# A change to a kernel

A Trainium2 kernel in raw Bass. Each change is traced through the code before it is run; then its result is given, and at the end why.

## The inputs

From the reference program:

~~~python
D_MODEL = 2048
BATCH = 1
SEQ = 256
DEPTH = 1
CTX_LEN = 256
GRID_W = 64
MIX_WIDTH = D_MODEL
MLSTM_HEAD_DIM = 128
MLSTM_HEADS = (MIX_WIDTH // 2) // MLSTM_HEAD_DIM
MLSTM_WIDTH = MLSTM_HEADS * MLSTM_HEAD_DIM
MLSTM_CHUNK = 128
DIFF_V_DIM = 128
DIFF_QK_DIM = DIFF_V_DIM // 2
DIFF_HEADS = (MIX_WIDTH - MLSTM_WIDTH) // DIFF_V_DIM
DIFF_WIDTH = DIFF_HEADS * DIFF_V_DIM
ROPE_FREQS = DIFF_QK_DIM // 4
ROPE_BASE = 10000.0
Q_BLOCK = 128
D_FF = 5632
CONV_W = 3
N_MOD = 6
EPS = 1e-6
OFF_MQ = 0
OFF_MK = MLSTM_WIDTH
OFF_MV = 2 * MLSTM_WIDTH
OFF_MO = 3 * MLSTM_WIDTH
OFF_MG = 4 * MLSTM_WIDTH
OFF_DQ = OFF_MG + 4 * MLSTM_HEADS
OFF_DK = OFF_DQ + DIFF_HEADS * 2 * DIFF_QK_DIM
OFF_DV = OFF_DK + DIFF_HEADS * 2 * DIFF_QK_DIM
IN_COLS = OFF_DV + DIFF_WIDTH
DEPTH_2 = 2
ROPE_THETA = 10000.0
GQA_HEADS = 8
GQA_KV_HEADS = 2
GQA_GROUP = GQA_HEADS // GQA_KV_HEADS
GQA_HEAD_DIM = 128
GQA_WIDTH = GQA_HEADS * GQA_HEAD_DIM
MLA_HEADS = 8
MLA_NOPE_DIM = 128
MLA_ROPE_DIM = 64
def setup_inputs(seed=0):
    out = dict(first_inputs(seed))
    for name, value in second_inputs(seed + 1).items():
        if name != "x":
            out[name + "_2"] = value
    return out
def setup_inputs(seed=0):
    import zlib
    import numpy as np
    out = dict(_drawn_inputs(seed))
    spreads = {}
    factors = {'g_pre_mix': 4.003,
     'g_post_mix': 3.4,
     'conv_qk_b': 8.0,
     'g_mlstm': 6.493,
     'lambda_q1': 8.0,
     'lambda_k1': 2.952,
     'lambda_q2': 2.944,
     'g_diff': 4.935,
     'g_pre_ffn': 2.818,
     'g_post_ffn': 3.78,
     'conv_ffn_b': 7.447,
     'ctx_2': 4.299,
     'b_ada_2': 8.0,
     'norm_g_2': 8.0,
     'q_gain_2': 8.0,
     'k_gain_2': 8.0,
     'cq_gain_2': 8.0,
     'ckv_gain_2': 8.0,
     'w_uq_2': 3.735,
     'final_g_2': 2.911}
    for name, (base, spread) in spreads.items():
        noise = np.random.default_rng([zlib.crc32(name.encode()), seed]).standard_normal(out[name].shape)
        drawn = base * np.exp(spread * noise) if base else spread * noise
        out[name] = __import__('jax').numpy.asarray(drawn.astype(out[name].dtype))
    for name, factor in factors.items():
        out[name] = (out[name] * factor).astype(out[name].dtype)
    return out
~~~

## The kernel

This version passes the check below. Parts that the changes do not touch are left out, as marked.

~~~python
import math
from contextlib import ExitStack
import numpy as np
import concourse.bass as bass
from concourse import mybir
F32 = mybir.dt.float32
F32R = mybir.dt.float32r
I32 = mybir.dt.int32
ACT = mybir.ActivationFunctionType
ALU = mybir.AluOpType
AX_X = mybir.AxisListType.X
P = 128
D = 2048
KT = D // P
LAT_TILES = (0, 1)
ALL_TILES = (0, 1, 2, 3)
CTX_TILES = (2, 3)
TOK = 4 * P
HEADS = 8
HD = 128
# ... lines 21 to 25 left out
UNIT_K = 2
UNIT_W = 512
FMA_W = 1024
RAW_SLOTS = 7
SPLIT_SLOTS = 4
# ... lines 31 to 36 left out
C_IDENT, C_TRIU, C_TRIL = 0, 128, 256
# ... lines 38 to 75 left out
class Group:
    def __init__(self, kind, w, ktiles, col, width, tiles, lhs, act, dve, pe=None, pool=None, store=None):
        self.kind, self.w, self.ktiles, self.col, self.width = kind, w, ktiles, col, width
        self.tiles, self.lhs = tiles, lhs
# ... lines 80 to 89 left out
        self.bank = 0
        self.number = None
        self.leave_after = LEAVE_AFTER
# ... lines 93 to 98 stand in the diff
    if g.leave_units is None:
        return min(at + g.leave_after, len(steps))
    mains = [i for i, (m, _) in enumerate(steps) if i > at and m.kind != "F"]
# ... lines 102 to 117 left out
        end = len(steps)
# ... lines 119 to 133 left out
def build(nc, A):
    ctx = ExitStack()
    with ctx:
        def sem(name):
            return ctx.enter_context(nc.semaphore(name))
        BASE = 16512
        KB = 1024
# ... lines 141 to 145 left out
        def place(name, shape, at, dt=F32):
            return nc.alloc_sbuf_tensor_at(name, shape, dt, offset=at)
        banks = [ctx.enter_context(nc.psum_tensor(f"bank{i}", [P, 512], F32)) for i in range(8)]
# ... lines 149 to 161 left out
        tiny = small("tiny", 128)
# ... lines 163 to 165 left out
        ident = cst[:, C_IDENT:C_IDENT + P]
# ... lines 167 to 169 left out
        pick = [cst[:, C_E3 + 1:C_E3 + 3], cst[:, C_E3:C_E3 + 2]]
# ... lines 171 to 174 left out
        raw = [place(f"raw{i}", [P, UNIT_K * UNIT_W], R0 + 4 * KB * i) for i in range(RAW_SLOTS)]
        w_hi = [place(f"w_hi{i}", [P, UNIT_K * UNIT_W], R0 + 4 * KB * (RAW_SLOTS + i), F32R) for i in range(SPLIT_SLOTS)]
        w_lo = [place(f"w_lo{i}", [P, UNIT_K * UNIT_W], R0 + 4 * KB * (RAW_SLOTS + SPLIT_SLOTS + i), F32R) for i in range(SPLIT_SLOTS)]
        raw_landed = [sem(f"raw_landed{i}") for i in range(RAW_SLOTS)]
# ... lines 179 to 181 left out
        evac_act = sem("evac_act")
        evac_dve = sem("evac_dve")
# ... lines 184 to 195 left out
        aux_landed = sem("aux_landed")
# ... lines 197 to 217 left out
        lat_hi = sem("lat_hi")
        lat_lo = sem("lat_lo")
# ... lines 220 to 238 left out
        t_dve = sem("t_dve")
        t_pool = sem("t_pool")
# ... lines 241 to 246 stand in the diff
        a_probs = sem("a_probs")
        a_tr = sem("a_tr")
        a_trcopy = sem("a_trcopy")
        a_pv = sem("a_pv")
        a_out = sem("a_out")
# ... lines 252 to 265 left out
        def chain(eng, who, ins):
            counts[who] += 1
            ins.then_inc(order[who], 1)
            eng.wait_ge(order[who], counts[who])
        x_spill = nc.dram_tensor("x_spill", [2 * P, D], F32, kind="Internal").ap()
# ... lines 271 to 275 left out
        def stage(early=None, ready=None, fill=0, **engines):
            stage_count[0] += 1
# ... lines 278 to 287 stand in the diff
                    g.fmas.append(counted["fma"])
                    slot_free.append((fma_done, counted["fma"]))
# ... lines 290 to 366 left out
        def head_norms(dve, parts, stats, scratch, after=None):
# ... lines 368 to 494 left out
        stage(early={"act": s0_act_loads}, pool=s0_pool, pe=s0_pe, act=s0_act, dve=s0_dve)
# ... lines 496 to 512 left out
                    def act(e, g, i=i):
                        if i >= 2:
                            e.wait_ge(mod_out, i - 1)
                        e.activation(mrow[i % 2][0:4, :], banks[g.bank][0:4, :], ACT.Copy).then_inc(row_ready, 1)
# ... lines 517 to 525 left out
                    def dve(e, g, i=i, vec=vec, q=q):
                        e.wait_ge(mod_out, i + 1)
                        e.tensor_copy(modv[:, vec, 4 * q:4 * q + 4, :],
                                      banks[g.bank + 1][:, 8 * (i % 2):8 * (i % 2) + 8].rearrange("p (k c) -> p k c", c=2)
                                      ).then_inc(mod_evac_dve, 1)
# ... lines 531 to 536 left out
        def sum_groups(w, b, pair, blk, vec=None, both=0, row=None, gain=None):
            out = []
            for half in range(D // FMA_W):
# ... lines 540 to 546 left out
                turned = max(acc_used[a] for a in mine)
# ... lines 548 to 552 left out
                def pool(e, mine=mine, turned=turned, zeroed=zeroed, col=col, row0=row0, half=half):
                    if turned:
                        e.wait_ge(sum_out, turned)
# ... lines 556 to 560 left out
                def prefill(e, row0=row0, half=half):
                    if row0:
                        e.wait_ge(rows_stored, 16 * row0)
                    if gain is not None:
                        for h in range(2):
                            e.dma_start(row_out[32 * h:32 * h + 1, :],
                                        gain[FMA_W * half + 512 * h:FMA_W * half + 512 * h + 512].rearrange("(o d) -> o d", o=1)
# ... lines 568 to 574 stand in the diff
                    else:
                        e.wait_ge(fma_done, g.fmas[j - 1])
# ... lines 577 to 580 left out
                def pe(e, g, mine=mine):
                    e.wait_ge(fma_done, g.fmas[-1])
                    e.wait_ge(evac_act, g.banks_from.number + 1)
                    e.wait_ge(evac_dve, g.banks_from.number + 1)
# ... lines 585 to 636 left out
        n_seen = {"k": KT, "x": 4, "sq": 1, "res": 0}
# ... lines 638 to 642 left out
        def norm_join(group0, X, nt, dg, tmp, hi, lo, gain, v_shift, v_scale, pre, late):
# ... lines 644 to 699 left out
            def hooks(steps):
                def parts(at):
# ... lines 702 to 714 left out
        def turn_piece(X, tiles, k, hi, lo, scale):
            n = n_seen["lat"] = n_seen.get("lat", 0) + 1
            w = P * len(tiles)
            def pe(e, bank):
                e.wait_ge(lat_lo, n - 1)
                for t in range(len(tiles)):
                    mm = e.transpose(bank[:, P * t:P * t + P], X[:, t, P * k:P * k + P], ident)
                mm.then_inc(lat_tr, 1)
            def act(e, bank):
                e.wait_ge(lat_tr, n)
                e.activation(hi[:, k, 0:w], bank[:, 0:w], ACT.Copy, scale=vecT[:, scale + k:scale + k + 1]).then_inc(lat_hi, 1)
            def dve(e, bank):
                e.wait_ge(lat_hi, n)
# ... lines 728 to 746 stand in the diff
            n_seen["cat"] += KT
            nt = len(tiles)
            b0 = 4 - 4 * (counted["main"] % 2)
# ... lines 750 to 763 left out
                def act(e):
                    for i in (2 * q, 2 * q + 1):
                        e.wait_ge(cat_tr, base + i + 1)
                        e.activation(hi[:, 2 * order[q] + i % 2, 0:w], banks[b0 + i % 4][:, 0:w], ACT.Copy).then_inc(cat_hi_done, 1)
# ... lines 768 to 788 left out
            def turned(e):
                e.wait_ge(cat_tr, base + KT)
            return hooks, ready, turned
        def act_copies(dst, func=ACT.Copy):
            def act(e, g):
                for j, t in enumerate(g.tiles):
                    if j % 2 == 0:
                        last = e.activation(dst(t), banks[g.bank + j][:, 0:g.width], func)
                last.then_inc(evac_act, 1)
            return act
        def dve_copies(dst):
            def dve(e, g):
                for j, t in enumerate(g.tiles):
                    if j % 2 == 1:
                        last = e.tensor_copy(dst(t), banks[g.bank + j][:, 0:g.width])
                last.then_inc(evac_dve, 1)
            return dve
        def proj(w, ktiles, col, width, tiles, lhs, dst):
            return Group("A", w, ktiles, col, width, tiles, lhs, act_copies(dst), dve_copies(dst))
        def proj_act(w, ktiles, col, width, tiles, lhs, dst):
            def act(e, g):
                for j, t in enumerate(g.tiles):
                    last = e.activation(dst(t), banks[g.bank + j][:, 0:g.width], ACT.Copy)
                last.then_inc(evac_act, 1)
            def dve(e, g):
# ... lines 814 to 820 stand in the diff
            N = len(items)
            ib, hb, kb = a_items[0], a_heads[0], a_kheads[0]
            a_items[0] += N
# ... lines 824 to 826 left out
            keys = nk * P
# ... lines 828 to 831 left out
            if C == 2:
                q_bank, k_bank, scores_banks, turned, products = banks[7], banks[1], ((2, 3), (0, 5)), (4, 4), (6, 6)
            else:
                q_bank, k_bank, scores_banks, turned, products = banks[0], banks[1], ((2,), (3,)), (4, 5), (6, 7)
            lag = 3 - C
            def pe_prep(e, h):
                g = hb + h
                if new_k(h):
                    if h > 0:
                        e.wait_ge(a_kcopy, kidx(h))
                    for n, t in enumerate(key_tiles):
                        e.transpose(k_bank[:, P * n:P * n + P], k_of(h, t), ident)
                if h > 0:
# ... lines 845 to 853 stand in the diff
            def pe_scores(e, i):
                h, n = items[i]
                gi = ib + i
                e.wait_ge(a_kcopy, kidx(h) + 1)
                e.wait_ge(a_qcopy, hb + h + 1)
                if i >= 2:
                    e.wait_ge(a_exp, gi - 1)
                for c in range(C):
# ... lines 862 to 871 stand in the diff
                e.wait_ge(a_exp if C == 1 else a_probs, gi + 1)
                if i >= lag:
                    e.wait_ge(a_trcopy, gi - lag + 1)
                for j in range(nk):
                    mm = e.transpose(banks[turned[i % 2]][:, P * j:P * j + P], Pb[:, i % 2, 0, P * j:P * j + P], ident)
                mm.then_inc(a_tr, 1)
            def pe_pv(e, i):
                h, n = items[i]
                gi = ib + i
                e.wait_ge(a_trcopy, gi + 1)
                if i >= lag:
                    e.wait_ge(a_out, gi - lag + 1)
# ... lines 884 to 905 left out
            def act_exp(e, i):
# ... lines 907 to 912 left out
                for c in range(C):
                    last = e.activation(Pb[:, i % 2, c, 0:keys], sbank(i, c)[:, 0:keys], ACT.Exp,
                                        bias=stat(i, c, 0), accum_out=stat(i, c, 1))
                last.then_inc(a_exp, 1)
            def stat(i, c, what, n=1):
                o = 72 + (i % 4) * 4 * C + what * C + c
                return tiny[:, o:o + n]
            def act_trcopy(e, i):
                gi = ib + i
                e.wait_ge(a_tr, gi + 1)
                if i >= 2:
                    e.wait_ge(a_pv, gi - 1)
                e.activation(PT[:, i % 2, 0:keys], banks[turned[i % 2]][:, 0:keys], ACT.Copy).then_inc(a_trcopy, 1)
# ... lines 926 to 938 left out
            def dve_qcopy(e, h):
                e.wait_ge(a_prep, hb + h + 1)
# ... lines 941 to 948 stand in the diff
                if i >= 4:
                    e.wait_ge(a_out, ib + i - 3)
                for c in range(C):
                    last = e.reduce_max(stat(i, c, 0), sbank(i, c)[:, 0:keys], AX_X, negate=True)
                last.then_inc(a_max, 1)
            def dve_probs(e, i):
                e.wait_ge(a_exp, ib + i + 1)
                if C == 1:
                    e.reciprocal(stat(i, 0, 2), stat(i, 0, 1)).then_inc(a_probs, 1)
# ... lines 958 to 960 left out
                e.scalar_tensor_tensor(Pb[:, i % 2, 0, 0:keys], Pb[:, i % 2, 1, 0:keys], stat(i, 0, 3),
                                       Pb[:, i % 2, 0, 0:keys], ALU.mult, ALU.add).then_inc(a_probs, 1)
            def dve_out(e, i):
                h, n = items[i]
# ... lines 965 to 977 stand in the diff
                        dve_qcopy(e, items[s + 3][0])
                    if s in extra:
                        extra[s][2](e, k_bank)
# ... lines 981 to 986 left out
                    if C == 2 and 0 <= s + 1 < N:
                        dve_probs(e, s + 1)
                    for n in range(ahead):
# ... lines 990 to 995 stand in the diff
        mods = mod_groups(w_mod, b_mod, 0, [(0, 0), (1, 1)])
# ... lines 997 to 1023 left out
            def dve(e):
                e.tensor_scalar(x1[:, t, :], x1[:, t, :], tiny[:, 56 + t:57 + t], None, ALU.mult).then_inc(norm_x, 1)
# ... lines 1026 to 1038 left out
            def act(e):
                for k in range(k0, k0 + 2):
                    e.wait_ge(norm_tr, k + 1)
                    e.activation(xT[:, k, :], banks[2 + k % XB][:, :], ACT.Copy).then_inc(norm_copy, 1)
            return act
        def start_scales(q):
            def dve(e):
                sc = modv[:, 1, QK * q:QK * q + QK, :]
                g = vecT[:, V_GMIX + QK * q:V_GMIX + QK * q + QK].unsqueeze(2).broadcast_to([P, QK, 2])
                e.wait_ge(mod_evac_dve, 2 * q + 2)
                e.scalar_tensor_tensor(sc, sc, 1.0, g, ALU.add, ALU.mult).then_inc(norm_mod, 1)
# ... lines 1050 to 1078 left out
            def pe(e):
                e.wait_ge(norm_split, k + 2)
# ... lines 1081 to 1089 left out
        gs = []
# ... lines 1091 to 1142 left out
        for at, k0, k1 in ((7, 0, 6), (11, 6, 12), (15, 12, 16)):
# ... lines 1144 to 1175 left out
        dq0.bank, dk0.bank = 2, 4
# ... lines 1177 to 1217 left out
            def act(e, g):
                ap(e, g)
                e.wait_ge(conv_in, 4 * n + 4)
                e.sem_inc(evac_act, 1)
# ... lines 1222 to 1234 left out
            g = Group("B", w_in, KT, col, 512, tiles, lhs1, act, lambda e, g: dp(e, g, (0, 1)))
# ... lines 1236 to 1248 left out
            def act(e, g):
                for j in (0, 2):
                    last = e.activation(mv[:, j, 4 * q:4 * q + 4, 0:HD],
                                        banks[g.bank + j][:, :].rearrange("p (h d) -> p h d", d=HD), ACT.Copy)
                last.then_inc(evac_act, 1)
            def dve(e, g):
                for j in (1, 3):
                    last = e.tensor_copy(mv[:, j, 4 * q:4 * q + 4, 0:HD],
                                         banks[g.bank + j][:, :].rearrange("p (h d) -> p h d", d=HD))
                last.then_inc(evac_dve, 1)
            return Group("A", w_in, KT, 2048 + 512 * q, 512, ALL_TILES, lhs1, act, dve)
        def act_only(dst, func):
            def act(e, g):
                for j, t in enumerate(g.tiles):
                    last = e.activation(dst(t), banks[g.bank + j][:, 0:g.width], func)
                last.then_inc(evac_act, 1)
            def dve(e, g):
                e.wait_ge(unit_used, g.units[-1] + 1)
                e.sem_inc(evac_dve, 1)
# ... lines 1268 to 1280 left out
            def act(e):
                for h in range(HEADS):
                    last = e.activation(o1[:, 0, HD * h:HD * h + HD], o1[:, t, 1024 + HD * h:1024 + HD * h + HD], ACT.Square,
                                        accum_out=tiny[:, 8 * t + h:8 * t + h + 1])
                last.then_inc(diff_sq, 1)
                e.wait_ge(diff_sq, t + 1)
# ... lines 1287 to 1292 left out
            def dve(e):
                e.wait_ge(aux_landed, n_aux_gd)
                for h in range(h0, h0 + 4):
                    x = o1[:, t, 1024 + HD * h:1024 + HD * h + HD]
                    last = e.scalar_tensor_tensor(x, x, tiny[:, 16 + 8 * t + h:17 + 8 * t + h], gdb[:, :], ALU.mult, ALU.mult)
                chain(e, "dve", last)
# ... lines 1299 to 1359 left out
            def dve(e):
                e.tensor_tensor(f[:, :, sh:P], a_[:, :, sh:P], a_[:, :, 0:P - sh], ALU.max)
                e.tensor_copy(f[:, :, 0:sh], a_[:, :, 0:sh])
                e.tensor_tensor(b[:, :, 0:P - sh], b_[:, :, 0:P - sh], b_[:, :, sh:P], ALU.max)
                chain(e, "dve", e.tensor_copy(b[:, :, P - sh:P], b_[:, :, P - sh:P]))
# ... lines 1365 to 1429 left out
            def pe(e):
                e.wait_ge(t_dve, g_dve + n)
# ... lines 1432 to 1639 left out
        stage(fill=SPLIT_SLOTS, pe=m_pe, act=m_act, pool=m_pool, dve=m_dve)
# ... lines 1641 to 1676 left out
            return Group("A", w, ktiles, 512 * i, 512, LAT_TILES, lhs, act, dve)
        def residual(last_group, u, X, out, junk, need, ctx_done=None):
# ... lines 1679 to 1684 left out
            def act(e):
                for n, (t, h) in enumerate(halves):
                    e.wait_ge(norm_res, rb + n + 1)
                    chain(e, "act", e.activation(junk[:, :], out[:, t, 1024 * h:1024 * h + 1024], ACT.Square,
                                                 accum_out=tiny[:, 8 + n:9 + n]))
                e.sem_inc(norm_sq, 1)
# ... lines 1691 to 1781 left out
        gs = []
# ... lines 1783 to 1797 left out
        load2, need2 = residual_load(X2, x_spill, gate2, 1, rows_ffn)
# ... lines 1799 to 1819 left out
        def down_hooks(steps):
            def parts(at):
# ... lines 1822 to 1830 left out
        def layer(l, RA, RB, X, pre_norm, prev, late):
            last = l == 1
            tag = f"l{l}"
            qt = LAT_TILES if last else ALL_TILES
            nq = len(qt)
            hi = place(tag + "_hT_hi", [P, KT, TOK], RA, F32R)
            lo = place(tag + "_hT_lo", [P, KT, TOK], RA + 32 * KB, F32R)
            tmp = place(tag + "_tmp", [P, 4, TOK], RB + 40 * KB)
            dg = place(tag + "_dg", [P, 4, P], RB + 48 * KB)
            w = A["w_in_2"][l]
            q = place(tag + "_q", [P, nq, 1024], RB)
            k = place(tag + "_k", [P, 4, 256], RB + 16 * KB)
            v = place(tag + "_v", [P, 4, 256], RB + 20 * KB)
            cq = place(tag + "_cq", [P, nq, 512], RB + 24 * KB)
            ckv_kr = place(tag + "_ckv_kr", [P, 4, 576], RB + 32 * KB)
            ckv, kr = ckv_kr[:, :, 0:512], ckv_kr[:, :, 512:576]
            gst = [place(f"{tag}_gst{i}", [P, nq, 512], RB + 41 * KB + 8 * KB * i) for i in range(2)]
            lhs = (hi, lo)
            scr = place(tag + "_scr", [P, 1024], RB + 57 * KB)
            stats = place(tag + "_stats", [P, 256], RB + 61 * KB)
            nh = 8 * nq + 8
            nl = nq + 4
            ms_h, y_h, t_h = (stats[:, 40 * i:40 * i + nh] for i in range(3))
            ms_l, y_l, t_l = (stats[:, 128 + 16 * i:128 + 16 * i + nl] for i in range(3))
            ckv_rest = stats[:, 176:180]
            def squares(e, g, stat, parts):
                n = len(g.tiles)
                for j in list(range(0, n, 2)) + list(range(1, n, 2)):
                    if j == 1:
                        e.wait_ge(evac_dve, g.number + 1)
# ... lines 1861 to 1863 left out
                last.then_inc(evac_act, 1)
# ... lines 1865 to 1871 left out
                return Group("A", w, ktiles, col, width, tiles, lhs, act, dve_copies(dst))
# ... lines 1873 to 1928 left out
            def heads_rsqrt(e):
                e.wait_ge(evac_act, q_group.number + 1)
                e.wait_ge(aux_landed, need)
# ... lines 1932 to 1935 left out
                def dve(e):
                    for x, y in heads:
                        last = e.scalar_tensor_tensor(x, x, y, gain, ALU.mult, ALU.mult)
                    chain(e, "dve", last)
                return dve
            def heads_rope(x, t):
                c = C_GROPE + 128 * t
                return rope_parts(x, x.shape[1], 64, cst[:, c:c + 64], cst[:, c + 64:c + 128], scr[:, 0:512], scr[:, 512:1024])
            def kr_rope(e):
                e.wait_ge(evac_act, kr_group.number + 1)
                for t in LAT_TILES:
                    c = C_MROPE + 64 * t
                    rope_halves(e, kr[:, t:t + 1, :], 1, 32, cst[:, c:c + 32], cst[:, c + 32:c + 64], stats[:, 192:224], stats[:, 224:256])
            def lat_rsqrt(e):
                e.wait_ge(evac_act, kr_group.number + 1)
                chain(e, "dve", e.tensor_tensor(ms_l[:, nq:nl], ms_l[:, nq:nl], ckv_rest, ALU.add))
                rsqrt_start(e, ms_l, y_l, t_l, 1.0 / 512)
            def lat_rsqrt_rest(e):
                rsqrt_steps(e, ms_l, y_l, t_l, 2)
                e.sem_inc(lat_rs, 1)
            def lat_scale(i0, i1):
                def act(e):
                    e.wait_ge(lat_rs, rs_now)
                    e.wait_ge(evac_dve, kr_group.number + 1)
                    for i in range(i0, i1):
                        x_ = cq[:, i, :] if i < nq else ckv[:, i - nq, :]
                        e.activation(x_, x_, ACT.Copy, scale=y_l[:, i:i + 1]).then_inc(lat_scaled, 1)
# ... lines 1963 to 1987 left out
            def gates_stored(e):
                e.wait_ge(g_stored[0], 16 * (n_gst_now // 2))
# ... lines 1990 to 1999 stand in the diff
                    place(tag + "_gP", [P, 2, 1, TOK], T + 8 * KB), place(tag + "_gPT", [P, 2, TOK], T + 12 * KB))
            def gqa(qtiles, ktiles, extra={}, ahead=0, probs_free=None):
                attention(HEADS, qtiles, ktiles, 1, HD ** -0.5,
                          lambda h, t: q[:, t, HD * h:HD * h + HD],
                          lambda h, t: k[:, t, HD * (h // 4):HD * (h // 4) + HD],
                          lambda h, t: v[:, t, HD * (h // 4):HD * (h // 4) + HD],
                          lambda h, t: o[:, t, HD * h:HD * h + HD], bufs, group=4, extra=extra, ahead=ahead, probs_free=probs_free)
            gqa(LAT_TILES, ALL_TILES, {FIRST + n: p for n, p in enumerate(pieces)}, 3 if last else 0,
# ... lines 2008 to 2023 stand in the diff
            def qr_ready(e):
                e.wait_ge(evac_act, uq_group.number + 1)
            def qr_hooks(steps):
                hooks = {"pe": {}, "act": {}, "dve": {}, "pool": {}}
# ... lines 2028 to 2034 stand in the diff
                    hook(hooks, "dve", main_units(steps, 1 + n, uq_group), part)
                return hooks
            if last:
                gemms(gs, hooks=qr_hooks)
# ... lines 2039 to 2046 stand in the diff
                e.wait_ge(g_stored[1], 16 * (n_gst_now // 2))
                aux_dmas(e, [(gl[:, :, :], g_spill[0:P * nq, :].rearrange("(t p) d -> p t d", p=P))])
            n_gl = n_seen["gl"] = n_seen.get("gl", 0) + nq
            def gl_gate(e):
                gl_pool(e)
                e.wait_ge(aux_landed, need2)
# ... lines 2053 to 2069 stand in the diff
            n_gate = 1 if last else 2
            load_gate = gate_load(gate, 4 if last else 2, n_gate, rows_l1 if last else rows_l0)
# ... lines 2072 to 2087 left out
            def res_act(i):
                def act(e, g):
                    for j, t in enumerate(g.tiles):
                        e.wait_ge(res_out, n_res + nq * i + j + 1)
                        chain(e, "act", e.activation(rj[:, :], Xr[:, t, 512 * i:512 * i + 512], ACT.Square,
                                                     accum_out=tiny[:, 4 * t + i:4 * t + i + 1]))
# ... lines 2094 to 2110 left out
                def dve(e):
                    c = slice(512 * i, 512 * i + 512)
                    for t in LAT_TILES:
                        x_ = e.tensor_tensor(zf[:, t, c], Xr[:, t, c], fg_[:, c], ALU.mult)
                    chain(e, "dve", x_)
# ... lines 2116 to 2218 left out
        def _(sp):
            for phase in [what for kind, _, what in program if kind == "gemms"]:
                for g, j in phase.steps:
                    s = g.slots[j]
                    if s == 0:
                        for t in range(4):
                            src = x_dram if t < 2 else ctx_dram
                            sp.dma_start(x1[:, t, :], src[P * (t % 2):P * (t % 2) + P, :]).then_inc(x_landed[t], 16)
                    if s >= RAW_SLOTS:
                        freed, count = slot_free[s - RAW_SLOTS]
                        sp.wait_ge(freed, count)
                    if g.kind == "F":
                        sp.dma_start(raw[s % RAW_SLOTS][:, :], g.w[P * j:P * (j + 1), g.col:g.col + FMA_W]
# ... lines 2232 to 2237 stand in the diff
            out_t = A["out"][0]
            for h in range(2):
                c = slice(1024 * h, 1024 * h + 1024)
                sp.wait_ge(fin_dve_out, h + 1)
                sp.dma_start(out_t[0:P, c], zf[:, 0, c]).then_inc(out_landed, 16)
                sp.wait_ge(fin_act_out, h + 1)
                sp.dma_start(out_t[P:2 * P, c], zf[:, 1, c]).then_inc(out_landed, 16)
            sp.wait_ge(out_landed, 64)
        def act_split(e, g, j):
# ... lines 2247 to 2253 stand in the diff
                         ACT.Copy).then_inc(hi_ready, 1)
        def act_leave(e, g):
# ... lines 2256 to 2260 left out
        def _(act):
# ... lines 2262 to 2277 left out
        def _(dve):
# ... lines 2279 to 2380 left out
~~~

## The check

Each version is built for the chip and then run in the instruction-level simulator with its race detector on. The run must end, and the outputs must be finite and agree with the reference within bounds. A version can fail by a data race, a semaphore race, a deadlock, NaN or inf, wrong values, a read of memory that it has not written, or a refusal by the build. The simulator fills memory that was never written with NaN and refuses most reads of bytes that still belong to an earlier tile.

## Change 1, to the kernel above

~~~diff
--- before.py
+++ after.py
@@ -93,6 +93,8 @@
         self.leave_units = None
         self.later = []
         self.order = list(range(self.n_units))
+        self.pick = None
+        self.landed = []
         self.banks_from = None
         self.sums_from = None
 def leave_step(steps, at, g):
@@ -241,6 +243,8 @@
         a_prep = sem("a_prep")
         a_kcopy = sem("a_kcopy")
         a_qcopy = sem("a_qcopy")
+        a_qhi = sem("a_qhi")
+        k_hi_done = sem("k_hi_done")
         a_scores = sem("a_scores")
         a_max = sem("a_max")
         a_exp = sem("a_exp")
@@ -278,10 +282,13 @@
             program.append(("stage", (early, ready, fill), engines))
         counted = {"main": 0, "slot": 0, "unit": 0, "fma": 0, "sum": 0, "group": 0, "mod": 0}
         slot_free = []
+        landings = [0] * RAW_SLOTS
         acc_turned = [0, 0]
         def number_units(steps):
             for g, j in steps:
                 g.slots.append(counted["slot"])
+                landings[counted["slot"] % RAW_SLOTS] += 16 if g.pick is None else 16 * UNIT_K
+                g.landed.append(landings[counted["slot"] % RAW_SLOTS])
                 counted["slot"] += 1
                 if g.kind == "F":
                     counted["fma"] += 1 + g.both
@@ -568,7 +575,7 @@
                                         ).then_inc(rows_stored, 16)
                 def fma(e, g, j, mine=mine, inits=inits):
                     s = g.slots[j]
-                    e.wait_ge(raw_landed[s % RAW_SLOTS], 16 * (s // RAW_SLOTS + 1))
+                    e.wait_ge(raw_landed[s % RAW_SLOTS], g.landed[j])
                     if j == 0:
                         for a in mine:
                             e.wait_ge(acc_ready[a], 16 * inits[a])
@@ -728,19 +735,19 @@
                 e.scalar_tensor_tensor(lo[:, k, 0:w], bank[:, 0:w], vecT[:, scale + k:scale + k + 1],
                                        hi[:, k, 0:w].bitcast(F32), ALU.mult, ALU.subtract).then_inc(lat_lo, 1)
             return pe, act, dve
-        def rows_piece(X, dst):
+        def rows_piece(X, hi, lo):
             n = n_seen["lat"] = n_seen.get("lat", 0) + 1
             def pe(e, bank):
                 e.wait_ge(lat_lo, n - 1)
                 for t in range(4):
-                    mm = e.transpose(bank[0:64, P * t:P * t + P], X[:, t, :], ident)
+                    mm = e.transpose(bank[:, P * t:P * t + P], X[:, t, :].unsqueeze(1).broadcast_to([P, 2, 64]), ident)
                 mm.then_inc(lat_tr, 1)
             def act(e, bank):
                 e.wait_ge(lat_tr, n)
-                e.activation(dst[:, :], bank[0:64, :], ACT.Copy).then_inc(lat_hi, 1)
+                e.activation(hi[:, :], bank[:, :], ACT.Copy).then_inc(lat_hi, 1)
             def dve(e, bank):
                 e.wait_ge(lat_hi, n)
-                e.sem_inc(lat_lo, 1)
+                e.tensor_tensor(lo[:, :], bank[:, :], hi[:, :].bitcast(F32), ALU.subtract).then_inc(lat_lo, 1)
             return pe, act, dve
         def turn_join(group0, X, tiles, hi, lo, order, held=0, more=None):
             base = n_seen.setdefault("cat", 0)
@@ -814,7 +821,7 @@
                 e.sem_inc(evac_dve, 1)
             return Group("A", w, ktiles, col, width, tiles, lhs, act, dve)
         a_items, a_heads, a_kheads = [0], [0], [0]
-        def attention(nheads, qtiles, key_tiles, comps, scale, q_of, k_of, v_of, out_of, bufs, group=1, rope=None, pool=None, gated=None, extra={}, ahead=0, probs_free=None):
+        def attention(nheads, qtiles, key_tiles, comps, scale, q_of, k_of, v_of, out_of, bufs, group=1, pool=None, extra={}, ahead=0, probs_free=None):
             qT, kT, Pb, PT = bufs
             nq, nk = len(qtiles), len(key_tiles)
             items = [(h, n) for h in range(nheads) for n in range(nq)]
@@ -845,9 +852,6 @@
                     e.wait_ge(a_qcopy, g)
                 for n, t in enumerate(qtiles):
                     mm = e.transpose(q_bank[:, P * n:P * n + P], q_of(h, t), ident)
-                if rope is not None:
-                    for n, t in enumerate(qtiles):
-                        mm = e.transpose(q_bank[0:64, P * (nq + n):P * (nq + n) + P], rope[2](h, t), ident)
                 mm.then_inc(a_prep, 1)
             def sbank(i, c):
                 return banks[scores_banks[i % 2][c]]
@@ -862,10 +866,7 @@
                     r = slice(64 * c, 64 * c + 64) if C == 2 else slice(0, P)
                     b = sbank(i, c)
                     mm = e.matmul(b[:, 0:keys], qT[r, h % 2, P * n:P * n + P], kT[r, kidx(h) % 2, 0:keys],
-                                  start=True, stop=rope is None)
-                    if rope is not None:
-                        qr, kr = rope[0:2]
-                        mm = e.matmul(b[:, 0:keys], qr[:, h % 2, P * n:P * n + P], kr[:, 0:keys], start=False, stop=True)
+                                  start=True, stop=True)
                 mm.then_inc(a_scores, 1)
             def pe_turn(e, i):
                 gi = ib + i
@@ -941,8 +942,6 @@
                 if h >= 2:
                     e.wait_ge(a_scores, ib + (h - 1) * nq)
                 last = e.tensor_scalar(qT[:, h % 2, 0:nq * P], q_bank[:, 0:nq * P], scale, None, ALU.mult)
-                if rope is not None:
-                    last = e.tensor_scalar(rope[0][:, h % 2, 0:nq * P], q_bank[0:64, nq * P:2 * nq * P], scale, None, ALU.mult)
                 last.then_inc(a_qcopy, 1)
             def dve_max(e, i):
                 e.wait_ge(a_scores, ib + i + 1)
@@ -965,13 +964,7 @@
                 e.wait_ge(a_pv, ib + i + 1)
                 e.wait_ge(a_probs, ib + i + 1)
                 o = out_of(h, qtiles[n])
-                if gated is not None:
-                    if i == 0:
-                        e.wait_ge(aux_landed, gated[1])
-                    e.scalar_tensor_tensor(o, banks[products[i % 2]][:, 0:P], stat(i, 0, 2), gated[0](h, qtiles[n]),
-                                           ALU.mult, ALU.mult).then_inc(a_out, 1)
-                else:
-                    e.tensor_scalar(o, banks[products[i % 2]][:, 0:P], stat(i, 0, 2), None, ALU.mult).then_inc(a_out, 1)
+                e.tensor_scalar(o, banks[products[i % 2]][:, 0:P], stat(i, 0, 2), None, ALU.mult).then_inc(a_out, 1)
             def dve(e):
                 for s in range(-3, N + 1):
                     if 0 <= s + 3 < N and items[s + 3][1] == 0:
@@ -990,6 +983,130 @@
                         if s == N - 2 * (ahead - n) + 1:
                             fill["dve"](e, n)
             stage(fill=ahead, pe=pe, act=act, dve=dve, pool=pool or (lambda e: None))
+        a_splits = [0]
+        def latent_attention(qtiles, keys_of, qn, qr_tok, k_hi, k_lo, kr_hi, kr_lo, v_of, out_of, bufs, gated, pool):
+            q_hi, q_lo, qr, Pb, PT = bufs
+            nq = len(qtiles)
+            items = [(h, n) for h in range(HEADS) for n in range(nq)]
+            N = len(items)
+            ib, hb, sb = a_items[0], a_heads[0], a_splits[0]
+            a_items[0] += N
+            a_heads[0] += HEADS
+            a_splits[0] += HEADS
+            w = nq * P
+            q_bank, score_banks, turned, products = banks[0], (2, 3), (4, 5), (6, 7)
+            def span_of(i):
+                tiles = keys_of(qtiles[items[i][1]])
+                return tiles, slice(P * tiles[0], P * tiles[-1] + P), P * len(tiles)
+            def pe_prep(e, h):
+                if h > 0:
+                    e.wait_ge(a_qcopy, hb + h)
+                for n, t in enumerate(qtiles):
+                    mm = e.transpose(q_bank[:, P * n:P * n + P],
+                                     qr_tok[:, t, 64 * h:64 * h + 64].unsqueeze(1).broadcast_to([P, 2, 64]), ident)
+                mm.then_inc(a_prep, 1)
+            def act_prep(e, h):
+                if h >= 2:
+                    e.wait_ge(a_scores, ib + (h - 1) * nq)
+                e.activation(q_hi[:, h % 2, 0:w], qn[:, h, 0:w], ACT.Copy)
+                e.wait_ge(a_prep, hb + h + 1)
+                e.activation(qr[:, h % 2, 0:w], q_bank[:, 0:w], ACT.Copy).then_inc(a_qhi, 1)
+            def dve_prep(e, h):
+                e.wait_ge(a_qhi, sb + h + 1)
+                low = qr[64:128, h % 2, 0:w]
+                e.tensor_tensor(low, q_bank[64:128, 0:w], low.bitcast(F32), ALU.subtract)
+                e.tensor_tensor(q_lo[:, h % 2, 0:w], qn[:, h, 0:w], q_hi[:, h % 2, 0:w].bitcast(F32),
+                                ALU.subtract).then_inc(a_qcopy, 1)
+            def pe_scores(e, i):
+                h, n = items[i]
+                _, c, keys = span_of(i)
+                b = banks[score_banks[i % 2]][:, 0:keys]
+                r = slice(P * n, P * n + P)
+                e.wait_ge(a_qcopy, hb + h + 1)
+                if i >= 2:
+                    e.wait_ge(a_exp, ib + i - 1)
+                e.matmul(b, q_hi[:, h % 2, r], k_hi[:, h, c], start=True, stop=False)
+                e.matmul(b, q_hi[:, h % 2, r], k_lo[:, h, c], start=False, stop=False)
+                e.matmul(b, q_lo[:, h % 2, r], k_hi[:, h, c], start=False, stop=False)
+                e.matmul(b, qr[:, h % 2, r], kr_hi[:, c], start=False, stop=False)
+                e.matmul(b, qr[:, h % 2, r], kr_lo[:, c], start=False, stop=True).then_inc(a_scores, 1)
+            def pe_turn(e, i):
+                e.wait_ge(a_exp, ib + i + 1)
+                if i >= 2:
+                    e.wait_ge(a_trcopy, ib + i - 1)
+                for j in range(len(span_of(i)[0])):
+                    mm = e.transpose(banks[turned[i % 2]][:, P * j:P * j + P], Pb[:, i % 2, P * j:P * j + P], ident)
+                mm.then_inc(a_tr, 1)
+            def pe_pv(e, i):
+                tiles = span_of(i)[0]
+                e.wait_ge(a_trcopy, ib + i + 1)
+                if i >= 2:
+                    e.wait_ge(a_out, ib + i - 1)
+                for j, t in enumerate(tiles):
+                    mm = e.matmul(banks[products[i % 2]][:, 0:P], PT[:, i % 2, P * j:P * j + P], v_of(items[i][0], t),
+                                  start=j == 0, stop=j == len(tiles) - 1)
+                mm.then_inc(a_pv, 1)
+            def pe(e):
+                for s in range(-3, N + 1):
+                    if 0 <= s + 3 < N and items[s + 3][1] == 0:
+                        pe_prep(e, items[s + 3][0])
+                    if 0 <= s + 2 < N:
+                        pe_scores(e, s + 2)
+                    if 0 <= s < N:
+                        pe_turn(e, s)
+                    if 0 <= s - 1 < N:
+                        pe_pv(e, s - 1)
+            def stat(i, what):
+                o = 72 + 4 * (i % 4) + what
+                return tiny[:, o:o + 1]
+            def act_exp(e, i):
+                keys = span_of(i)[2]
+                e.wait_ge(a_max, ib + i + 1)
+                if i >= 2:
+                    e.wait_ge(a_tr, ib + i - 1)
+                e.activation(Pb[:, i % 2, 0:keys], banks[score_banks[i % 2]][:, 0:keys], ACT.Exp,
+                             bias=stat(i, 0), accum_out=stat(i, 1)).then_inc(a_exp, 1)
+            def act_trcopy(e, i):
+                keys = span_of(i)[2]
+                e.wait_ge(a_tr, ib + i + 1)
+                if i >= 2:
+                    e.wait_ge(a_pv, ib + i - 1)
+                e.activation(PT[:, i % 2, 0:keys], banks[turned[i % 2]][:, 0:keys], ACT.Copy).then_inc(a_trcopy, 1)
+            def act(e):
+                for s in range(-3, N + 1):
+                    if 0 <= s + 3 < N and items[s + 3][1] == 0:
+                        act_prep(e, items[s + 3][0])
+                    if 0 <= s + 1 < N:
+                        act_exp(e, s + 1)
+                    if 0 <= s < N:
+                        act_trcopy(e, s)
+            def dve_max(e, i):
+                e.wait_ge(a_scores, ib + i + 1)
+                if i >= 4:
+                    e.wait_ge(a_out, ib + i - 3)
+                e.reduce_max(stat(i, 0), banks[score_banks[i % 2]][:, 0:span_of(i)[2]], AX_X, negate=True).then_inc(a_max, 1)
+            def dve_sums(e, i):
+                e.wait_ge(a_exp, ib + i + 1)
+                e.reciprocal(stat(i, 2), stat(i, 1)).then_inc(a_probs, 1)
+            def dve_out(e, i):
+                h, n = items[i]
+                if i == 0:
+                    e.wait_ge(aux_landed, gated[1])
+                e.wait_ge(a_pv, ib + i + 1)
+                e.wait_ge(a_probs, ib + i + 1)
+                e.scalar_tensor_tensor(out_of(h, qtiles[n]), banks[products[i % 2]][:, 0:P], stat(i, 2), gated[0](h, qtiles[n]),
+                                       ALU.mult, ALU.mult).then_inc(a_out, 1)
+            def dve(e):
+                for s in range(-3, N + 1):
+                    if 0 <= s + 3 < N and items[s + 3][1] == 0:
+                        dve_prep(e, items[s + 3][0])
+                    if 0 <= s + 2 < N:
+                        dve_max(e, s + 2)
+                    if 0 <= s + 1 < N:
+                        dve_sums(e, s + 1)
+                    if 0 <= s - 1 < N:
+                        dve_out(e, s - 1)
+            stage(pe=pe, act=act, dve=dve, pool=pool)
         w_mod, b_mod = A["w_mod"][0], A["b_mod"]
         x1 = place("b1_x", [P, 4, D], W0)
         x_dram, ctx_dram = A["x"][0], A["ctx"][0]
@@ -1990,10 +2107,11 @@
             gemms(gs, sums_g0 + sums_l1[0] if not last else sums_g1, then=gates_stored,
                   hosts=None if last else [(5, 15), (24, 19), (46, 15), (65, 13)],
                   hooks=in_hooks, ready=ready_norm, prev=prev, fill=3, late=late)
-            krT = place(tag + "_krT", [64, TOK], RB + 57 * KB)
+            kr_hi = place(tag + "_kr_hi", [P, TOK], RB + 60 * KB, F32R)
+            kr_lo = place(tag + "_kr_lo", [P, TOK], RB + 62 * KB, F32R)
             pieces = [turn_piece(cq, qt, k_, cqT_hi, cqT_lo, V_CQ[l]) for k_ in range(4)]
             pieces += [turn_piece(ckv, ALL_TILES, k_, ckT_hi, ckT_lo, V_CKV[l]) for k_ in range(4)]
-            pieces.append(rows_piece(kr, krT))
+            pieces.append(rows_piece(kr, kr_hi, kr_lo))
             FIRST = 6
             T = RB + 41 * KB
             bufs = (place(tag + "_gqT", [P, 2, TOK], T), place(tag + "_gkT", [P, 2, TOK], T + 4 * KB),
@@ -2008,16 +2126,56 @@
                 (g_stored[1], 16 * (n_gst_now // 2)))
             if not last:
                 gqa(CTX_TILES, CTX_TILES, {}, 3)
-            qm = place(tag + "_qm", [P, nq, 1536], RB)
-            kvm = place(tag + "_kvm", [P, 4, D], RB + 24 * KB)
-            out_by = [proj if last or i == 6 else proj_act for i in range(7)]
-            gs = [out_by[i](A["w_uq_2"][l], 4, 512 * i, 512, qt, (cqT_hi, cqT_lo), lambda t, i=i: qm[:, t, 512 * i:512 * i + 512])
-                  for i in range(3)]
-            gs += [out_by[3 + i](A["w_ukv_2"][l], 4, 512 * i, 512, ALL_TILES, (ckT_hi, ckT_lo),
-                                 lambda t, i=i: kvm[:, t, 512 * i:512 * i + 512]) for i in range(4)]
-            qrT = place(tag + "_qrT", [64, 2, 256], RA + 32 * KB)
-            sc1 = place(tag + "_rs1", [P, 256], RB + 59 * KB)
-            sc2 = place(tag + "_rs2", [P, 256], RB + 60 * KB)
+            k_hi = place(tag + "_k_hi", [P, HEADS, TOK], RB, F32R)
+            k_lo = place(tag + "_k_lo", [P, HEADS, TOK], RB + 16 * KB, F32R)
+            qn = place(tag + "_qn", [P, HEADS, P * nq], RB + 32 * KB)
+            qr_tok = place(tag + "_qr_tok", [P, nq, 512], RB + 48 * KB)
+            vm = place(tag + "_vm", [P, 4, HEADS * HD], RA + 32 * KB)
+            sc1 = place(tag + "_rs1", [P, 256], RB + 56 * KB)
+            sc2 = place(tag + "_rs2", [P, 256], RB + 57 * KB)
+            mla_scale = 192.0 ** -0.5
+            def q_nope(h0):
+                def act(e, g):
+                    for j in range(4):
+                        last = e.activation(qn[:, h0 + j, :], banks[g.bank + j][:, 0:P * nq], ACT.Copy, scale=mla_scale)
+                    last.then_inc(evac_act, 1)
+                def dve(e, g):
+                    e.sem_inc(evac_dve, 1)
+                g = Group("B", A["w_uq_2"][l], 4, 0, 512, qt, (cqT_hi, cqT_lo), act, dve)
+                g.pick = (192, 0, HD, h0, 4)
+                return g
+            def q_rope():
+                def act(e, g):
+                    for j, t in enumerate(g.tiles):
+                        last = e.activation(qr_tok[:, t, :], banks[g.bank + j][:, :], ACT.Copy, scale=mla_scale)
+                    last.then_inc(evac_act, 1)
+                def dve(e, g):
+                    e.sem_inc(evac_dve, 1)
+                g = Group("A", A["w_uq_2"][l], 4, 0, 512, qt, (cqT_hi, cqT_lo), act, dve)
+                g.pick = (192, HD, 64, 0, HEADS)
+                return g
+            def k_nope(h0):
+                kn = n_seen["k_nope"] = n_seen.get("k_nope", 0) + 4
+                def act(e, g):
+                    for j in range(4):
+                        last = e.activation(k_hi[:, h0 + j, :], banks[g.bank + j][:, :], ACT.Copy)
+                        last.then_inc(k_hi_done, 1)
+                    e.wait_ge(k_hi_done, kn)
+                    e.sem_inc(evac_act, 1)
+                def dve(e, g):
+                    for j in range(4):
+                        e.wait_ge(k_hi_done, kn - 3 + j)
+                        last = e.tensor_tensor(k_lo[:, h0 + j, :], banks[g.bank + j][:, :], k_hi[:, h0 + j, :].bitcast(F32),
+                                               ALU.subtract)
+                    last.then_inc(evac_dve, 1)
+                g = Group("B", A["w_ukv_2"][l], 4, 0, 512, ALL_TILES, (ckT_hi, ckT_lo), act, dve)
+                g.pick = (256, 0, HD, h0, 4)
+                return g
+            def v_part(h0, how):
+                g = how(A["w_ukv_2"][l], 4, 0, 512, ALL_TILES, (ckT_hi, ckT_lo), lambda t: vm[:, t, HD * h0:HD * h0 + 512])
+                g.pick = (256, HD, HD, h0, 4)
+                return g
+            gs = [q_nope(0), q_nope(4), q_rope(), k_nope(0), k_nope(4), v_part(0, proj_act), v_part(4, proj)]
             uq_group = gs[2]
             for g in gs[0:6]:
                 g.leave_units = 1
@@ -2028,7 +2186,7 @@
                 parts = []
                 for t in LAT_TILES:
                     c = C_MROPE + 64 * t
-                    x_ = qm[:, t, :].rearrange("p (n d) -> p n d", d=192)[:, :, HD:192]
+                    x_ = qr_tok[:, t, :].rearrange("p (n d) -> p n d", d=64)
                     parts += rope_parts(x_, HEADS, 32, cst[:, c:c + 32], cst[:, c + 32:c + 64], sc1[:, :], sc2[:, :])
                 hook(hooks, "dve", main_units(steps, 1, uq_group), qr_ready)
                 for n, part in enumerate(parts):
@@ -2039,8 +2197,9 @@
             else:
                 gemms(gs, sums_l1[1][0:1], hosts=[(2, 12)], hooks=qr_hooks)
             T = RA + 48 * KB
-            bufs2 = (place(tag + "_mqT", [P, 2, TOK], T), place(tag + "_mkT", [P, 2, TOK], T + 4 * KB),
-                     place(tag + "_mP", [P, 2, 1, TOK], T + 8 * KB), place(tag + "_mPT", [P, 2, TOK], T + 12 * KB))
+            bufs2 = (place(tag + "_mq_hi", [P, 2, TOK], T, F32R), place(tag + "_mq_lo", [P, 2, TOK], T + 4 * KB, F32R),
+                     place(tag + "_mqr", [P, 2, TOK], RB + 56 * KB, F32R),
+                     place(tag + "_mP", [P, 2, TOK], T + 8 * KB), place(tag + "_mPT", [P, 2, TOK], T + 12 * KB))
             gl = place(tag + "_gl", [P, nq, D], R0 + 4 * KB * RAW_SLOTS)
             need2 = aux_total(1)
             def gl_pool(e):
@@ -2053,17 +2212,10 @@
                 for t in range(nq):
                     e.tensor_tensor(o[:, t, 0:1024], o[:, t, 0:1024], gl[:, t, 0:1024], ALU.mult).then_inc(gl_done, 1)
                 e.wait_ge(gl_done, n_gl)
-            def mla(qtiles, ktiles, pool=None):
-                k0 = P * ktiles[0]
-                attention(HEADS, qtiles, ktiles, 1, 192.0 ** -0.5,
-                          lambda h, t: qm[:, t, 192 * h:192 * h + HD], lambda h, t: kvm[:, t, 256 * h:256 * h + HD],
-                          lambda h, t: kvm[:, t, 256 * h + HD:256 * h + 256],
-                          lambda h, t: o[:, t, 1024 + HD * h:1024 + HD * h + HD], bufs2,
-                          rope=(qrT, krT[:, k0:TOK], lambda h, t: qm[:, t, 192 * h + HD:192 * h + 192]), pool=pool,
-                          gated=(lambda h, t: gl[:, t, 1024 + HD * h:1024 + HD * h + HD], need2))
-            mla(LAT_TILES, ALL_TILES, pool=gl_gate)
-            if not last:
-                mla(CTX_TILES, CTX_TILES)
+            latent_attention(qt, lambda t: ALL_TILES if t in LAT_TILES else CTX_TILES, qn, qr_tok, k_hi, k_lo, kr_hi, kr_lo,
+                             lambda h, t: vm[:, t, HD * h:HD * h + HD],
+                             lambda h, t: o[:, t, 1024 + HD * h:1024 + HD * h + HD], bufs2,
+                             (lambda h, t: gl[:, t, 1024 + HD * h:1024 + HD * h + HD], need2), gl_gate)
             c_hi = place(tag + "_cat_hi", [P, KT, P * nq], RB, F32R)
             c_lo = place(tag + "_cat_lo", [P, KT, P * nq], RB + 8 * KB * nq, F32R)
             gate = place(tag + "_gate", [P, 1 if last else 2, D], RA + 32 * KB)
@@ -2232,6 +2384,13 @@
                                      ).then_inc(raw_landed[s % RAW_SLOTS], 16)
                         continue
                     r = slice(UNIT_K * P * g.order[j], UNIT_K * P * (g.order[j] + 1))
+                    if g.pick is not None:
+                        stride, off, run, h0, nh = g.pick
+                        parts = g.w[r, :].rearrange("(k p) (h s) -> p k h s", p=P, s=stride)[:, :, h0:h0 + nh, off:off + run]
+                        to = raw[s % RAW_SLOTS][:, 0:UNIT_K * g.width].rearrange("p (k h s) -> p k h s", k=UNIT_K, s=run)
+                        for kk in range(UNIT_K):
+                            sp.dma_start(to[:, kk, :, :], parts[:, kk, :, :]).then_inc(raw_landed[s % RAW_SLOTS], 16)
+                        continue
                     sp.dma_start(slot(raw[s % RAW_SLOTS], g.width),
                                  g.w[r, g.col:g.col + g.width].rearrange("(k p) n -> p k n", p=P)
                                  ).then_inc(raw_landed[s % RAW_SLOTS], 16)
@@ -2247,7 +2406,7 @@
             if g.kind == "F":
                 return
             s, u = g.slots[j], g.units[j]
-            e.wait_ge(raw_landed[s % RAW_SLOTS], 16 * (s // RAW_SLOTS + 1))
+            e.wait_ge(raw_landed[s % RAW_SLOTS], g.landed[j])
             if u >= SPLIT_SLOTS:
                 e.wait_ge(unit_used, u - SPLIT_SLOTS + 1)
             e.activation(slot(w_hi[u % SPLIT_SLOTS], g.width), slot(raw[s % RAW_SLOTS], g.width),
~~~

### Trace

1. Hunks in order.
- `Group` gains `pick` and `landed`.
- New semaphores `a_qhi`, `k_hi_done`.
- `number_units` keeps `landings` per raw slot; `fma` and `act_split` wait on `g.landed[j]`.
- `rows_piece` gives `kr_hi`/`kr_lo` on 128 partitions.
- `attention` loses `rope` and `gated`.
- `latent_attention` is new: banks 0, 2-7, `tiny` 72-87, five buffers.
- `layer` places `kr_hi`, `kr_lo`, `k_hi`, `k_lo`, `qn`, `qr_tok`, `vm`, `sc1`, `sc2` and builds seven picked groups.
- The rope hook reads `qr_tok`; `bufs2` is remade; two `mla` calls become one stage.
- SP issues two DMAs per picked unit.

2. Landing counts. A picked unit adds `16 * UNIT_K` = 32, and SP issues one DMA per `kk` in 0 and 1, each +16. An ordinary or F unit adds 16 and gets one DMA. If a slot stood at 48, a picked unit makes 80 and the next ordinary one 96. Could a later DMA's engines fill an earlier count? The DMA page warns of this for two DMAs sharing a semaphore. Here the wait asks for the sum of both, and the next load of that slot sits behind `sp.wait_ge(freed, count)`. The printed waits are complete; whether a left-out line keeps the old formula cannot be seen.

3. Picked shapes. `q_nope`: 256 rows, (h s) with s=192, heads h0..h0+3, columns 0:128 give [128,2,4,128]; `to` is 1024 columns as (2,4,128). `q_rope`: (192,128,64,0,8) gives [128,2,8,64] against (2,8,64). The `k_nope` and V picks use stride 256, offsets 0 and 128, run 128. Each fills 512 columns per k tile, the layout of the ordinary load. `kk` is indexed away, and partitions stay in dim 0.

4. Space and overlap in RB, nq=4. `k_hi` 8*512*4 = 16 KB at 0-16, `k_lo` 16-32, `qn` 32-48, `qr_tok` 4*512*4 = 8 KB at 48-56, `sc1` 56-57, `sc2` 57-58, `_mqr` 56-60, `kr_hi` 60-62, `kr_lo` 62-64. Does 62-64 belong to the region? `c_lo` starts at RB+32 KB and runs 32 KB, so RB+64 KB was already used. `_mqr` covers `sc1`/`sc2`, met in step 9.

5. `kr_hi` lies over `scr` (57-61) and `stats` (61-62). Are those still needed? The kr piece is the ninth. Its transposes wait `lat_lo` n-1, a DVE completion behind all earlier DVE work on `stats` and `scr`. ACT writes after `lat_tr`, and its own `y_l` reads came before, since the cq and ckv pieces need the scaled values. The placing of head scaling is left out, but it must precede the GQA transposes of q and k.

6. `rows_piece`: the input is [P,2,64] with step 0 in the middle, 128 columns, output [128,128]. Rows 64-127 duplicate 0-63. ACT copies to F32R, DVE waits `lat_hi` and subtracts, so the two never read the bank together. The repeated read is a legal free-dimension pattern. Whether the builder's transpose accepts a three-dimensional input against a two-dimensional output is not printed.

7. The up projections. `vm` (16 KB) is at RA+32..48, `bufs2` without `_mqr` at RA+48..64. The placing of cqT and ckT is left out. Had ckT been below RA+48, the V evacuation would overwrite an operand of the last group; this cannot be settled from the print. `k_nope`: ACT increments `k_hi_done` four times; `kn` is 4, 8, then 12, 16 in layer 1. DVE waits kn-3+j, values 1,2,3,4 for the first, so it reads bank j only after ACT has left it. ACT waits 4 before `sem_inc(evac_act)`, so that count means completion.

8. `q_nope` and `q_rope` on DVE do a bare `sem_inc(evac_dve, 1)`. Could a bank be refilled early? ACT's count comes on its last activation, and PE's reuse also needs `evac_act`. Could an increment overtake an earlier one? Before the first two, no DVE compute of these projections raises `evac_dve`. `v_part(0, proj_act)` follows the `k_nope(4)` subtraction. With `leave_units = 1` the DVE work for the V group's second unit should follow that leave, and PE needs it; part of `leave_step` is left out, so a small doubt stays. Rope parts still have 4 groups of 2 units after `uq_group`, as in the former seven groups. `v_part(4, proj)` ends with a DVE copy, later than the rope.

9. First writes of the attention. `act_prep(0)` writes `q_hi` before any wait, over RA+48. Might PE still read ckT there? ACT has just evacuated `v_part(4)`, whose banks hold finished sums, so those matmuls are done. It then waits `a_prep` before writing `_mqr` over the rope scratch; PE reads roped `qr_tok`, so it must come after the rope. What orders PE behind DVE at the stage border is in the left-out lines of `barrier` and `walk`; the `pe_prep` of the removed `mla` calls relied on the same border for `qm`.

10. `latent_attention`, layer 0: N=32, nq=4. s=-3: PE transposes head 0, ACT waits `a_prep` 1 (relative) and gives `a_qhi` 1, DVE gives `a_qcopy` 1. s=-2: scores of item 0 wait `a_qcopy` 1. s=1: head 1 is prepared, PE waiting `a_qcopy` 1. s=5: head 2; ACT waits `a_scores` 4, items 0-3 issued by s=1. s=25: head 7 waits 24, items issued by s=21. Layer 1, nq=2: head 2 at s=1 waits 2, issued by s=-1. No cycle: `a_exp` i-1 needs ACT's step s-1, `a_max` DVE's s-1, `a_tr` PE's same step, whose earlier waits are already met. s=32: only pv and out of item 31.

11. Reuse. Score bank i%2 waits exp of i-2; `Pb` waits turn of i-2; turned bank waits `a_trcopy` of i-2; `PT` waits pv of i-2; product bank waits out of i-2. `q_lo` slot h%2 is rewritten after `a_qhi`, itself after head h-2's scores. `q_bank` is refilled after `a_qcopy`, and DVE read it after ACT. Stats repeat every 4 and wait `a_out` i-3.

12. Arithmetic. `qr` rows 0-63 hold the rounded high part, 64-127 the remainder; against the duplicated `kr_hi` and `kr_lo` this yields all four rope products. The nope part drops only lo*lo. Context items use `c` = 256:512, keys 256, `vm` tiles 2 and 3. The scale is in `qn` and `qr_tok`; rope is linear. All matmul operands of the scores are F32R. The subtraction on partitions 64-128 starts in one quadrant for PSUM, SBUF and output; the `q_lo` one has both SBUF inputs at partition 0.

13. After the stage. `gate` at RA+32 KB covers `vm`, read until the last pv, where before it covered `qrT`. The gate's waits are left out; behind the concatenation's transposes on PE, whose matmuls complete in order, it would be safe. `gl` remains 32 KB over the split slots, and `gated[1]` is waited at item 0.

14. Weighing. No printed line gives a certain fault. The riskiest new accesses are `act_prep`'s unguarded first write of `q_hi`, closed by ACT having evacuated `v_part(4)`, and `_mqr` over the rope scratch, closed by `e.wait_ge(a_prep, hb + h + 1)`. Remaining doubts are the broadcast transpose input and the unseen placing of cqT/ckT. The forecast is a pass.

Verdict before the run: it passes the check (chance of passing: 75 in 100).

### Result

The version was refused by the build.

~~~text
AssertionError: matmul: the stationary operand (lhsT) lowers to [[2304, 128], [0, 2], [1, 64]], which must be a [K, M] pattern with exactly one free dimension (got 3 dims including the partition dim); slice or rearrange lhsT so its free dims merge (the compiler back end: "RHS AP can only have one free dimension")
  line 2515, in _: walk(pe, "pe", do)
  line 2366, in walk: what[who](e)
  line 893, in pe: extra[s][0](e, k_bank)
  line 743, in pe: mm = e.transpose(bank[:, P * t:P * t + P], X[:, t, :].unsqueeze(1).broadcast_to([P, 2, 64]), ident)
~~~

## Trying a fix

The message refuses the stationary operand of the transpose in `rows_piece`. In `[[2304, 128], [0, 2], [1, 64]]`, 2304 is the row of `ckv_kr`, 4 * 576 elements; `[0, 2]` and `[1, 64]` come from the added `.unsqueeze(1).broadcast_to([P, 2, 64])`. A zero step cannot merge with a unit step, so two free dimensions remain where one is allowed. Step 6 only doubted the output's shape and called the pattern legal. `pe_prep` of `latent_attention` makes the same operand from `qr_tok` and would be refused next. With the reads of the bank left as they are, a repair must still put the 64 columns on partitions 0-63 and 64-127 of the bank. Two transposes per tile, each with a plain 64-column input and its own half of the output partitions, do this without another buffer or a copy.

~~~diff
--- before.py
+++ after.py
@@ -741,5 +741,6 @@
                 e.wait_ge(lat_lo, n - 1)
                 for t in range(4):
-                    mm = e.transpose(bank[:, P * t:P * t + P], X[:, t, :].unsqueeze(1).broadcast_to([P, 2, 64]), ident)
+                    for r in (0, 64):
+                        mm = e.transpose(bank[r:r + 64, P * t:P * t + P], X[:, t, :], ident)
                 mm.then_inc(lat_tr, 1)
             def act(e, bank):
@@ -1003,6 +1004,6 @@
                     e.wait_ge(a_qcopy, hb + h)
                 for n, t in enumerate(qtiles):
-                    mm = e.transpose(q_bank[:, P * n:P * n + P],
-                                     qr_tok[:, t, 64 * h:64 * h + 64].unsqueeze(1).broadcast_to([P, 2, 64]), ident)
+                    for r in (0, 64):
+                        mm = e.transpose(q_bank[r:r + 64, P * n:P * n + P], qr_tok[:, t, 64 * h:64 * h + 64], ident)
                 mm.then_inc(a_prep, 1)
             def act_prep(e, h):
~~~

Each stationary operand now has one free dimension of 64, as in the removed rope transposes. The second output starts at partition 64, a legal column tile, and occupies other quadrants than the first. `lat_tr` and `a_prep` still rise once, on the last transpose, and matmuls complete in order. Space is unchanged. The risks are the builder's handling of an output at partition 64 and a later fault in the new stage that the refusal hid. A pass is likelier. Chance of passing: 73 in 100.

The patched version was refused by the build.

~~~text
DOES NOT COMPILE: (Matmult: I-26676)Source Kernel "kernel:"File "kernel.py",line 744 [INTERNAL_ERROR] [NCC_IBIR151] PSUM partition on transpose matrix multiplication outputs must be 0, got partition 64 instead!
[cut]
~~~

### A second try, on top of the first

The first fault is gone: the build now accepts the single free dimension. The first patch fell short in its output. `NCC_IBIR151` says that a transpose's PSUM output must start at partition 0 and that it got 64; line 744 is the transpose into `bank[r:r + 64, ...]` with `r` at 64. The rest of the message is cut. The same form in `pe_prep` would be refused as well. The refusal names transpose outputs, while an ordinary matmul takes its column tile from the output's start partition, and the Trainium skill's TensorE page allows 64. A matmul with the same 64 columns stationary and `ident` moving gives `X.T @ ident`, the same turned values. Using it for both halves keeps their arithmetic alike, so the high rows and the remainder rows match.

~~~diff
--- before.py
+++ after.py
@@ -742,5 +742,5 @@
                 for t in range(4):
                     for r in (0, 64):
-                        mm = e.transpose(bank[r:r + 64, P * t:P * t + P], X[:, t, :], ident)
+                        mm = e.matmul(bank[r:r + 64, P * t:P * t + P], X[:, t, :], ident, start=True, stop=True)
                 mm.then_inc(lat_tr, 1)
             def act(e, bank):
@@ -1005,5 +1005,6 @@
                 for n, t in enumerate(qtiles):
                     for r in (0, 64):
-                        mm = e.transpose(q_bank[r:r + 64, P * n:P * n + P], qr_tok[:, t, 64 * h:64 * h + 64], ident)
+                        mm = e.matmul(q_bank[r:r + 64, P * n:P * n + P], qr_tok[:, t, 64 * h:64 * h + 64], ident,
+                                      start=True, stop=True)
                 mm.then_inc(a_prep, 1)
             def act_prep(e, h):
~~~

The outputs at 64 now belong to ordinary F32 matmuls, so the transpose rule no longer applies. Each is one complete product over 128 columns; `start=True` clears bits but no data, so earlier tiles in the bank survive. Semaphore counts and space are unchanged. The risks are a refusal of an F32 matmul at column tile 64 and a later fault that two refusals hid, since nothing of the new stage has run yet. A pass remains likelier. Chance of passing: 72 in 100.

The patched version passed the check.

The run confirms that the build takes both pairs of ordinary matmuls and that the outputs agree within the bounds; the patched version was not run on a chip. It shows neither hunk alone, nor that "the same turned values" holds bit for bit. The patch cures the fault at both printed places, for two matmuls per tile in place of one transpose.

"Step 6 only doubted the output's shape" is false: it doubted "a three-dimensional input against a two-dimensional output". "A legal column tile" failed for transposes.

## Why change 1 failed

Two rules of the build decide the case; each comes from its own refusal. A stationary operand has exactly one free dimension, and in a transpose that operand is the data. An F32 transpose's PSUM output starts at partition 0, a limit that did not stop the ordinary F32 matmuls with outputs at 64.

Before the change both rules were kept: `rows_piece` turned the plain slice `X[:, t, :]` into `bank[0:64, ...]`, and the rope transposes turned 64 columns of `qm` into `q_bank[0:64, ...]`. The wish for a second copy on partitions 64-127 brought in the repeated operand, and the first repair moved the copy to the output side, where the second rule stood.

On a chip. The build refuses this version, so no program exists and nothing reaches a chip.

The trace in hindsight. Step 6 went wrong. It says "The repeated read is a legal free-dimension pattern", then leaves open whether the transpose accepts a three-dimensional input. A repeated read is taken as a Vector input, as the printed `broadcast_to([P, QK, 2])` of `start_scales` shows, but the stationary operand has a rule of its own, which the step did not ask about. The layout was computable from the print, while the transpose inputs whose slices are printed in the passing code are each one contiguous run, such as `X[:, t, P * k:P * k + P]`. The new operand form deserved far more weight than step 14's "remaining doubts" gave it.

Step 9 treated `pe_prep`'s transposes only for order and never asked about the same operand. Step 14's "No printed line gives a certain fault" was wrong too: the refused line of `rows_piece` is printed, and it is not among the accesses that the step calls the riskiest.

The first try made a like slip: it carried the column-tile rule for matmuls over to transposes, though the printed ones start at partition 0. The patched version keeps the column tile and gives up the transpose.

To carry over. When a change gives a transpose or lhsT a new access pattern, here through `unsqueeze` and `broadcast_to`, write out the lowered steps and counts: unless the free dimensions merge into one, this builder refuses the stationary operand. Check the output too: an F32 transpose has to start at PSUM partition 0, while an ordinary F32 matmul against the identity may start at another legal column tile, as at 64 here.
